# A change to a kernel

A Trainium2 kernel in raw Bass. Each change is traced through the code before it is run; then its result is given, and at the end why.

## The inputs

From the reference program:

~~~python
D_MODEL = 1024
BATCH = 1
SEQ = 256
DEPTH = 2
EPS = 1e-6
ROPE_THETA = 10000.0
NEG_INF = -1e30
D_FF = 2816
N_BRANCH = 3
MIX_WIDTH = 512
MLA_HEADS = 8
MLA_Q_RANK = 256
MLA_KV_RANK = 128
MLA_NOPE = 64
MLA_ROPE = 32
MLA_V = 64
MLA_QK = MLA_NOPE + MLA_ROPE
ATTN_BLOCK_Q = 128
GDN_HEADS = 4
GDN_DK = 128
GDN_DV = 128
GDN_CONV = 4
GDN_CHUNK = 64
MOBA_HEADS = 8
MOBA_DH = 64
MOBA_BLOCK = 256
MOBA_TOPK = 3
MOBA_QCHUNK = 64
IN_SPLITS = (
    MLA_Q_RANK,
    MLA_KV_RANK,
    MLA_ROPE,
    GDN_HEADS * GDN_DK,
    GDN_HEADS * GDN_DK,
    GDN_HEADS * GDN_DV,
    GDN_HEADS,
    GDN_HEADS,
    GDN_HEADS * GDN_DV,
    3 * MOBA_HEADS * MOBA_DH,
    N_BRANCH * D_MODEL,
)
D_IN = sum(IN_SPLITS)
SC_GROUPS = 8
SC_WIDTH = 512
SC_WIDTH_CONV = 3
CF_GROUPS = 8
CF_WIDTH = 512
CF_WIDTH_CONV = 31
EV_IN = 3 * SC_WIDTH + 2 * CF_WIDTH
EV_OUT_IN = SC_WIDTH + CF_WIDTH
LRU_HEADS = 8
LRU_WIDTH = 512
LRU_BLOCK = LRU_WIDTH // LRU_HEADS
LRU_CONV = 4
LRU_C = 8.0
def setup_inputs(seed=0):
    out = dict(first_inputs(seed))
    for name, value in second_inputs(seed + 1).items():
        if name != "x":
            out[name + "_2"] = value
    return out
def setup_inputs(seed=0):
    import zlib
    import numpy as np
    out = dict(_drawn_inputs(seed))
    spreads = {}
    factors = {'ffa_norm': 2.938,
     'mla_cq_norm': 8.0,
     'mla_ckv_norm': 8.0,
     'mla_q_norm': 8.0,
     'mla_k_norm': 8.0,
     'gdn_out_norm': 4.845,
     'moba_q_norm': 8.0,
     'moba_k_norm': 8.0,
     'ffb_norm': 3.761,
     'ev_cf_conv_b_2': 20.542,
     'ev_cf_ln_g_2': 21.388,
     'ev_cf_ln_b_2': 64.0,
     'od_lru_conv_b_2': 200.0,
     'od_lru_ba_2': 200.0,
     'od_lru_bx_2': 200.0,
     'od_q_norm_g_2': 143.672,
     'od_k_norm_g_2': 154.743,
     'ffn_conv_b_2': 64.0,
     'mix_norm_g_2': 2.86,
     'ffn_norm_g_2': 8.0,
     'od_lru_wa_2': 47.504,
     'od_lru_wx_2': 29.104,
     'od_lru_lam_2': 48.304,
     'od_lru_conv_w_2': 8.0}
    for name, (base, spread) in spreads.items():
        noise = np.random.default_rng([zlib.crc32(name.encode()), seed]).standard_normal(out[name].shape)
        drawn = base * np.exp(spread * noise) if base else spread * noise
        out[name] = jnp.asarray(drawn.astype(out[name].dtype))
    for name, factor in factors.items():
        out[name] = (out[name] * factor).astype(out[name].dtype)
    return out
~~~

## The kernel

This version passes the check below. Parts that the changes do not touch are left out, as marked.

~~~python
from contextlib import ExitStack
import numpy as np
import concourse.bass as bass
from concourse import mybir
F32 = mybir.dt.float32
F32R = mybir.dt.float32r
ACT = mybir.ActivationFunctionType
ALU = mybir.AluOpType
AX = mybir.AxisListType
PART = 128
TOK = 256
TT = TOK // PART
DM = 1024
KC = DM // PART
FF = 2816
FT = FF // PART
DEPTH = 2
EPS = 1e-6
NEG = -1e30
UC = 1024
RAW = 3
SLOTS = 6
AHEAD = SLOTS - 1
WARM = 16
MH, MD = 8, 64
LH, LN, LR, LV = 8, 64, 32, 64
LD = LN + LR
QR, KVR = 256, 128
GH, GD, GK = 4, 128, 4
CFK, SCK = 31, 3
TAP_STEP = 4
TAP_ROWS = PART // TAP_STEP
TAP_GROUPS = -(-CFK // TAP_STEP)
UPAD = TOK + TAP_STEP * TAP_GROUPS
USPAN = UPAD - TAP_STEP
DG, DH, DD = 3, 4, 64
DW = DG * DH * DD
# ... lines 38 to 43 stand in the diff
MIX_NORMS = (1, 4)
SUM_NORMS = tuple(sorted(FFN_NORMS + MIX_NORMS))
FFN_UNITS = (("ffa", 0), ("ffb", 0), ("ffa", 1), ("ffb", 1), ("ffn", 0), ("ffn", 1))
RAW_MIXES = (0, 1)
def plan():
    at, n = {}, 0
    def run(name, count):
        nonlocal n
        at[name] = n
        n += count
    for l in range(DEPTH):
        run(("ffa", l), 3 * FT)
        run(("small", l), 4)
        run(("gdn", l), 12)
        run(("z", l), 4)
        run(("moba", l), 12)
        run(("gates_a", l), 8)
        run(("gates_b", l), 8)
        run(("up", l), 3)
        run(("gates_c", l), 8)
        run(("branch", l), 12)
        run(("out", l), 8)
# ... lines 66 to 77 left out
def order():
    seq, pos = [], {}
    def take(name, units):
        pos[name] = len(seq)
        seq.extend(units)
# ... lines 83 to 130 left out
CONST, N_CONST = columns(
    [("ident", 128), ("tri", 128), ("id64", 64), ("m0", 64), ("m0t", 64), ("mt", (LEVELS - 2) * 64), ("causal", 128),
     ("cosm", TT * 32), ("sinm", TT * 32), ("cosl", TT * 16), ("sinl", TT * 16), ("rows", TAP_ROWS)])
LATE, N_LATE = columns([("dneg", 9 * 128), ("wa", 512), ("wx", 512)])
def constants():
    out, late = np.zeros((PART, N_CONST), np.float32), np.zeros((PART, N_LATE), np.float32)
# ... lines 137 to 142 left out
    put("rows", (i % TAP_ROWS == np.arange(TAP_ROWS)[None, :]).astype(np.float32))
# ... lines 144 to 172 left out
class Events:
    def __init__(self, sem, steps):
        self.sem, self.steps, self.done = sem, {s: n for n, s in enumerate(steps)}, 0
# ... lines 176 to 197 left out
def build(nc, stream, params, consts, late_in, x_in, out):
    with ExitStack() as ctx:
        def sb(name, shape, dt=F32):
            return ctx.enter_context(nc.sbuf_tensor(name, shape, dt))
        def sem(name):
            return ctx.enter_context(nc.semaphore(name))
        raw = sb("raw", [PART, RAW, UC])
        w_hi = sb("w_hi", [PART, SLOTS, UC], F32R)
        w_lo = sb("w_lo", [PART, SLOTS, UC], F32R)
        x = sb("x", [PART, KC, TOK])
        tmp = sb("tmp", [PART, KC, TOK])
        a_both = sb("a_both", [PART, 20, 2, TOK], F32R)
        a_hi, a_lo = a_both[:, :, 0, :], a_both[:, :, 1, :]
        par = sb("par", [PART, N_HALVED + N_WHOLE])
        con = sb("con", [PART, N_CONST])
        ones = sb("ones", [PART, PART])
        nhalf = sb("nhalf", [PART, 64])
        sc = sb("sc", [PART, 512])
        diag = sb("diag", [PART, TOK])
        gates = sb("gates", [PART, 24, TOK])
        arena = sb("arena", [PART, 13184])
        ps = ctx.enter_context(nc.psum_tensor("ps", [PART, 8, 512], F32))
# ... lines 220 to 225 left out
        consts_loaded = sem("consts_loaded")
        sq_sum, rrow_ready, gs_ready = sem("sq_sum"), sem("rrow_ready"), sem("gs_ready")
        lo_copied, gu_added = sem("lo_copied"), sem("gu_added")
        xg_hi, xg_ready = sem("xg_hi"), sem("xg_ready")
        x_ready, sq_ready, stat_ready, var_ready = sem("x_ready"), sem("sq_ready"), sem("stat_ready"), sem("var_ready")
        rs_ready, diag_ready, bc_ready = sem("rs_ready"), sem("diag_ready"), sem("bc_ready")
        hn_ready, h_hi_ready, h_ready = sem("hn_ready"), sem("h_hi_ready"), sem("h_ready")
        gate_act, gu_ready, gu_hi_ready, gu_split = sem("gate_act"), sem("gu_ready"), sem("gu_hi_ready"), sem("gu_split")
        conv_in, conv_used = sem("conv_in"), sem("conv_used")
        dve_chain, act_chain, pool_chain = sem("dve_chain"), sem("act_chain"), sem("pool_chain")
        loop_chain = sem("loop_chain")
        cb_ready, conv_ready, silu_th = sem("cb_ready"), sem("conv_ready"), sem("silu_th")
        z_th, zs_ready, m_ready, gate_evac = sem("z_th"), sem("zs_ready"), sem("m_ready"), sem("gate_evac")
        scores_ready, nmax_ready, exp_done, p_ready = sem("scores_ready"), sem("nmax_ready"), sem("exp_done"), sem("p_ready")
        pt_ps, pt_ready, o_ready, o_hi, o_split = sem("pt_ps"), sem("pt_ready"), sem("o_ready"), sem("o_hi"), sem("o_split")
        merge_read, mix_ready, mix_hi, mix_split = sem("merge_read"), sem("mix_ready"), sem("mix_hi"), sem("mix_split")
        pe_ev = [Events(sem("pe_step"), PE_STEPS)]
        dve_ev = [Events(sem("dve_step"), DVE_STEPS)]
        act_ev = [Events(sem("act_step"), ACT_STEPS)]
        pool_ev = [Events(sem("pool_step"), POOL_STEPS)]
        PE, DV, AC, PO = pe_ev[0], dve_ev[0], act_ev[0], pool_ev[0]
        PE2, DV2 = Events(sem("pe_step2"), PE2_STEPS), Events(sem("dve_step2"), DVE2_STEPS)
# ... lines 248 to 254 stand in the diff
        d_scores, d_nmax, d_exp, d_p = sem("d_scores"), sem("d_nmax"), sem("d_exp"), sem("d_p")
        d_ptps, d_pt, d_o, d_hi, d_lo = sem("d_ptps"), sem("d_pt"), sem("d_o"), sem("d_hi"), sem("d_lo")
        def before(t):
            return t - sum(n < t for n in FFN_NORMS)
        def wide_tiles(F):
            return (FT - 3) * (F // FT) + F % FT - 1
        def gate_at(l, i):
            return POS["gates", l] + i if i < EARLY_GATES else POS["late_gates", l] + i - EARLY_GATES
        def fill_at(l, fill):
            kind, i = fill
            return gate_at(l, i) if kind == "g" else POS["branch_gdn", l] + i
        def pair_stats(p):
            return [sc[:, 448 + 16 * p + 4 * i:452 + 16 * p + 4 * i] for i in range(4)]
        def half(name, i=0, n=1):
            lo, _ = HALVED[name]
            return par[:, lo + i:lo + i + n]
        def whole(name, i=0, n=1):
            lo, _ = WHOLE[name]
            return par[:, N_HALVED + lo + i:N_HALVED + lo + i + n]
        def const(name, i=0, n=None):
            lo, hi = CONST[name]
            return con[:, lo + i:(hi if n is None else lo + i + n)]
# ... lines 277 to 281 left out
        def over(ap, n):
            return ap.unsqueeze(2).broadcast_to([PART, ap.shape[1], n])
        def each(ap, n):
            return ap.unsqueeze(1).broadcast_to([PART, n, ap.shape[1]])
# ... lines 286 to 331 left out
        msum, mB = reg(4096, 4, 512), reg(0, 2, 512)
        gh2 = reg(1536, 2, TOK)
        gus = reg(2048, 2, 512)
        rrow = reg(3072, TOK)
        ssum = reg(3328, 2, TOK)
        glo = reg(3840, 2, TOK)
        F2 = 2 * DEPTH * FT
        gflat = gates[:, :, :].rearrange("p a b -> p (a b)")
        late = gflat[:, 0:N_LATE]
        dneg = late[:, 0:9 * 128].rearrange("p (a b) -> p a b", b=3 * 128)
        gr = lambda lo, *d: (gflat[:, lo:lo + int(np.prod(d))] if len(d) == 1 else
                             gflat[:, lo:lo + int(np.prod(d))].rearrange("p (a b) -> p a b", b=d[-1]))
        ub = reg(0, 4, UPAD)
        cf = reg(1152, 4, TOK)
        cx = reg(2176, 4, TOK + SCK - 1)
        csb = reg(3208, 4, TOK)
        ysc = reg(4232, 4, TOK)
        o2 = reg(5256, 8, TOK)
        lnth = reg(7304, 4, TOK)
        ur = reg(8328, 4 * TAP_STEP, USPAN)
        er, er2 = tmp[:, 4, :], tmp[:, 5, :]
        ev_pair = [reg(4232 + 512 * i, 512) for i in range(2)]
# ... lines 354 to 359 stand in the diff
        qkv = reg(3088, TT, 3 * DW)
        Pd = [reg(7696, 3, 384), reg(8848, 3, 384)]
        PTd = [reg(10000, 3, 384), reg(11152, 3, 384)]
        dsq = {"k": reg(10000, TT, DW), "q": reg(10000 + 2 * DW, TT, DW)}
        dil = {"k": qkv[:, :, DW:2 * DW], "q": qkv[:, :, 0:DW]}
        dss = {"k": sc[:, 352:376], "q": sc[:, 376:400]}
        drs = {"k": sc[:, 400:424], "q": sc[:, 424:448]}
        dgain = sc[:, 448:449]
        qTd, kTd = reg(0, 6, TOK), reg(1536, 6, TOK)
        orow = tmp[:, 0, :]
        thr, thi, aa = gr(2200, 4, TOK), gr(3224, 4, TOK), gr(4248, 4, TOK)
        tqb, gin = tmp[:, 0:4, :], tmp[:, 4:8, :]
        block = ctx.enter_context(nc.Block())
        @block.sync
        def _(sp):
            g0 = N_HALVED + WHOLE["ffa", 0][0]
            sp.dma_start(par[:, g0:g0 + KC], params[:, g0:g0 + KC]).then_inc(gain_loaded, 16)
            for i in range(2):
                sp.dma_start(x[:, 2 * i:2 * i + 2, :], x_in[:, 2 * i:2 * i + 2, :]).then_inc(x_loaded[i], 16)
            sp.dma_start(raw[:, 1, :], stream[1]).then_inc(raw_loaded[1], 16)
            sp.dma_start(raw[:, 2, :], stream[2]).then_inc(raw_loaded[2], 16)
            def load(u):
                sp.wait_ge(split_ready, u - RAW + 1)
                sp.dma_start(raw[:, u % RAW, :], stream[STREAM[u]]).then_inc(raw_loaded[u % RAW], 16)
            def load_ffn(n0):
                for u in range(max(n0, RAW), n0 + 4):
                    load(u)
                if n0 == 0:
                    sp.dma_start(con[:], consts).then_inc(consts_loaded, 16)
                with sp.Fori(0, FT - 2) as r:
                    for i, shift in enumerate((1, 1, -2)):
                        u = n0 + 4 + i
                        sp.wait_ge(split_ready, 3 * r + u - RAW + 1)
                        sp.dma_start(raw[:, u % RAW, :], stream[bass.ds(3 * r + u + shift, 1)].rearrange("o p n -> (o p) n")
                                     ).then_inc(raw_loaded[u % RAW], 16)
# ... lines 395 to 405 stand in the diff
                load_ffn(n0)
# ... lines 407 to 413 stand in the diff
                sp.dma_start(out[:, c, :], x[:, c, :]).then_inc(stored, 16)
            sp.wait_ge(stored, 16 * KC)
            sp.wait_ge(late_loaded, 16)
        @block.scalar
        def _(act):
            chain = [0]
            def link(ins):
                chain[0] += 1
                ins.then_inc(act_chain, 1)
                act.wait_ge(act_chain, chain[0])
            def split(u, j=0):
                if u >= UNITS:
                    return
                act.wait_ge(raw_loaded[u % RAW], 16 * (u // RAW + 1 + 2 * j))
                if u >= SLOTS:
                    act.wait_ge(unit_used, u - SLOTS + 1 + 6 * j)
                nc.scalar.activation(w_hi[:, u % SLOTS, :], raw[:, u % RAW, :], ACT.Copy).then_inc(hi_ready, 1)
            def norm(t):
                for c in range(KC):
                    act.wait_ge(x_ready, 8 * (t - 1) + c + 1)
                    nc.scalar.activation(tmp[:, c, :], x[:, c, :], ACT.Square).then_inc(sq_ready, 1)
                for c in range(KC):
# ... lines 436 to 544 left out
            def attention(l, kind, chunk, scale, rs=None):
                n0 = 8 * l + 4 * kind
                for j in range(4):
                    for f in FILLS[kind][j][0]:
# ... lines 549 to 554 left out
                    f, = FILLS[kind][j][1]
# ... lines 556 to 561 left out
                f = LAST_FILL[kind]
# ... lines 563 to 565 left out
            def mixer(l):
# ... lines 567 to 616 left out
                def moba_split(*units):
                    for i in units:
# ... lines 619 to 722 left out
                    v = ps[0:LD, b:b + 2, :].rearrange("p b (h t) -> p (b h) t", t=TOK)
                    if gain is None:
                        nc.scalar.activation(o, v, ACT.Copy).then_inc(*AC.sig(l, name))
                    else:
                        nc.scalar.activation(o, v, ACT.Copy, scale=gain).then_inc(*AC.sig(l, name))
                attention(l, 1, 8, None, sc[:, 192:208])
                for dp in range(4):
                    split(POS["branch_mla", l] + dp + AHEAD)
                    if dp:
                        mix_high(l, dp - 1)
                mix_high(l, 3)
                for k in range(KC):
                    split(POS["out", l] + k + AHEAD)
            def mix_high(l, dp):
                act.wait_ge(mix_ready, 4 * l + dp + 1)
                nc.scalar.activation(a_hi[:, 2 * dp:2 * dp + 2, :], msum[:, dp, :].rearrange("p (a b) -> p a b", b=TOK), ACT.Copy).then_inc(mix_hi, 1)
            def current_tap(F, p, j=0):
                lo = HALVED["fconv", (F - F2) // FT][0] + 4 * ((F - F2) % FT)
                w = par[:, lo + 2:lo + 3] if isinstance(j, int) else par[:, bass.ds(lo + 2 + 8 * j, 1)]
                b = par[:, lo + 3:lo + 4] if isinstance(j, int) else par[:, bass.ds(lo + 3 + 8 * j, 1)]
                act.wait_ge(gs_ready, F + 1 + 2 * j)
                nc.scalar.activation(gh2[:, p, :], gus[:, p, 0:TOK], ACT.Identity, scale=w, bias=b).then_inc(conv_in, 1)
# ... lines 745 to 754 stand in the diff
                        e = nc.scalar.activation(cf[:, i, :], bank(2 + p, (i % 2) * TOK, (i % 2 + 1) * TOK), ACT.Identity,
                                                 scale=0.5, bias=whole("cfbias", i))
                    e.then_inc(*AC2.sig(0, f"cf{p}"))
                for i in range(4):
                    u = n0 + 8 + 2 * i
                    if i < 3:
                        split(u + AHEAD)
                    if i in (1, 2):
                        conv_out(i - 1)
                    split(u + 1 + AHEAD)
                    if i == 2:
                        split(u + 2 + AHEAD)
                        for p in range(2):
                            act.wait_ge(*DV2.at(0, f"cen{p}"))
                            nc.scalar.activation(flat(tmp[:, 2 * p:2 * p + 2, :]), flat(cf[:, 2 * p:2 * p + 2, :]), ACT.Square
                                                 ).then_inc(*AC2.sig(0, f"lnsq{p}"))
                b0, e0 = n0 + 16, POS["ev_out"]
                split(b0 + AHEAD)
                split(b0 + 1 + AHEAD)
                def ysc_high(q):
                    act.wait_ge(b_read, q + 1)
                    nc.scalar.activation(a_hi[:, 8 + 2 * q:10 + 2 * q, :], o2[:, 2 * q:2 * q + 2, :], ACT.Copy).then_inc(*AC2.sig(0, f"ysc_hi{q}"))
# ... lines 777 to 791 left out
            def odd():
# ... lines 793 to 802 left out
                def dil_split(*units):
                    for i in units:
# ... lines 805 to 893 left out
            for l in range(DEPTH):
# ... lines 895 to 900 left out
                if l:
                    lo, hi = HALVED["cfconv"]
                    for j in range(TAP_STEP):
                        act.dma_start(wrep[TAP_ROWS * j:TAP_ROWS * (j + 1), :, :],
                                      params[:, lo:hi].rearrange("(q c) n -> c q n", c=TAP_ROWS)).then_inc(taps_loaded, 16)
                ffn(POS["ffb", l], F); F += FT
            for i, mix in enumerate((even, odd)):
# ... lines 908 to 918 left out
        def _(pool):
# ... lines 920 to 954 left out
            n_taps = 4 * TAP_STEP * TAP_GROUPS
            pool.wait_ge(mix_ready, 4 * DEPTH)
            nc.gpsimd.memset(wcomp, 0.0).then_inc(taps_set, 1)
            pool.wait_ge(taps_loaded, 16 * TAP_STEP)
            pool.wait_ge(taps_set, 1)
            for j in range(TAP_STEP):
                r, m = slice(TAP_ROWS * j, TAP_ROWS * (j + 1)), len(range(j, CFK, TAP_STEP))
                for i in range(4):
                    o = wcomp[r, TAP_STEP * TAP_GROUPS * i:TAP_STEP * TAP_GROUPS * (i + 1)].rearrange("p (q g) -> p q g", g=TAP_GROUPS)
                    nc.gpsimd.tensor_copy(o[:, :, 0:m], wrep[r, :, CFK * i + j:CFK * (i + 1):TAP_STEP]).then_inc(taps_set, 1)
            pool.wait_ge(taps_set, 1 + 4 * TAP_STEP)
            for c in range(4):
                part = slice(n_taps // 4 * c, n_taps // 4 * (c + 1))
                nc.gpsimd.tensor_tensor(wtap[:, part, :], each(const("rows"), n_taps // 4), over(wcomp[:, part], TAP_ROWS), ALU.mult
# ... lines 969 to 979 left out
        def _(dve):
# ... lines 981 to 991 left out
            def split(u, j=0):
                if u >= UNITS:
                    return
                dve.wait_ge(hi_ready, u + 1 + 6 * j)
                V.tensor_tensor(w_lo[:, u % SLOTS, :], raw[:, u % RAW, :], w_hi[:, u % SLOTS, :], ALU.subtract
                                ).then_inc(split_ready, 1)
            def update(t, units, factor, gain=None, mixer=None):
                for c in range(KC):
                    if c < KC - 2:
                        dve.wait_ge(bank_done, 3 * (t - 1) + c // 2 + 1)
                    else:
                        dve.wait_ge(unit_used, units)
                    V.scalar_tensor_tensor(x[:, c, :], bank(c // 2, (c % 2) * TOK, (c % 2 + 1) * TOK), factor, x[:, c, :],
                                           ALU.mult, ALU.add).then_inc(x_ready, 1)
                    if mixer is not None and c >= 2:
                        mixer_low(mixer, t, c - 2)
                if gain:
                    for c in range(KC):
                        gained_low(t, c, gain)
                    square_sums(t)
            def square_sums(t):
                dve.wait_ge(sq_ready, 8 * t + 8)
                link(V.tensor_tensor(tmp[:, 0:4, :], tmp[:, 0:4, :], tmp[:, 4:8, :], ALU.add))
                V.tensor_tensor(ssum, tmp[:, 0:2, :], tmp[:, 2:4, :], ALU.add).then_inc(sq_sum, 1)
            def variance(t, b=6):
# ... lines 1017 to 1026 stand in the diff
                    dve.wait_ge(gain_loaded, 16)
                    dve.wait_ge(x_loaded[c // 2], 16)
                else:
                    dve.wait_ge(x_ready, 8 * (t - 1) + c + 1)
                V.scalar_tensor_tensor(a_lo[:, c, :], x[:, c, :], whole(gain, c), a_hi[:, c, :], ALU.mult, ALU.subtract
                                       ).then_inc(h_ready, 1)
            def norm(t, gain):
                variance(t)
                scales(t)
                def low(c):
                    dve.wait_ge(h_hi_ready, 8 * t + c + 1)
                    V.tensor_tensor(a_lo[:, c, :], tmp[:, c, :], a_hi[:, c, :], ALU.subtract).then_inc(h_ready, 1)
                for c in range(KC):
                    V.scalar_tensor_tensor(tmp[:, c, :], x[:, c, :], whole(gain, c), bank(7, 0, TOK), ALU.mult, ALU.mult
                                           ).then_inc(hn_ready, 1)
                    if c >= 2:
                        low(c - 2)
                low(KC - 2)
                low(KC - 1)
            def scaled_narrow(p, u_end):
                dve.wait_ge(unit_used, u_end)
                V.tensor_tensor(gus[:, p, :].rearrange("p (a b) -> p a b", b=TOK), bank(4 + 2 * p).rearrange("p (a b) -> p a b", b=TOK),
# ... lines 1049 to 1058 left out
            def mix_norm(l, t):
# ... lines 1060 to 1065 left out
                scales(t)
# ... lines 1067 to 1092 left out
            def ffn(n0, F0, t, conv=False):
# ... lines 1094 to 1128 left out
                scales(t)
# ... lines 1130 to 1163 left out
            def score_max(g, scale, rs=None):
# ... lines 1165 to 1167 left out
                link(V.tensor_tensor(v, v, const("causal").unsqueeze(1).unsqueeze(1).broadcast_to([PART, 2, 2, 128]), ALU.add))
# ... lines 1169 to 1202 left out
            def attention(l, kind, chunk, scale, rs=None):
                n0 = 8 * l + 4 * kind
                if kind:
                    score_max(n0, scale, rs)
                for j in range(4):
                    first, (second,) = FILLS[kind][j]
                    if j < 3:
                        normalise(n0 + j)
                    if j or kind:
                        for f in first:
                            split(fill_at(l, f) + AHEAD)
                    if kind == 0 and j == 0:
# ... lines 1215 to 1217 left out
                    if kind == 0 and j == 0:
# ... lines 1219 to 1222 left out
                    if kind == 0 and j == 2:
                        normalise(n0 + 3)
                    if kind == 0 and j in (1, 2):
                        rope_tables(l, j)
                    if kind and j:
# ... lines 1228 to 1230 left out
                    if kind and j == 2:
                        normalise(n0 + 3)
                    if kind:
                        merge(l, 2 * j)
                o_low(n0 + 3, chunk + 3)
                split(fill_at(l, LAST_FILL[kind]) + AHEAD)
                if kind:
# ... lines 1238 to 1241 left out
            def rope_tables(l, j):
                for name in (("mlaq", "mlak")[j - 1],):
                    gain = whole((name, l), LN, LR).rearrange("p (s d) -> p s d", s=2).unsqueeze(1).broadcast_to([PART, TT, 2, 16])
                    for o, tab in zip(tabs[name], ("cosl", "sinl")):
                        n = tick(V.tensor_tensor(o.rearrange("p t (s d) -> p t s d", s=2),
                                                 const(tab).rearrange("p (t d) -> p t d", t=TT).unsqueeze(2).broadcast_to([PART, TT, 2, 16]),
# ... lines 1248 to 1266 left out
            def mixer(l):
# ... lines 1268 to 1283 left out
                beta, sp, g = sc[:, 104:112], sc[:, 232:240], sc[:, 240:248]
                def latents(p):
                    if p < 0:
# ... lines 1287 to 1290 left out
                        log1p(sc[:, 64:72], sp, sc[:, 248:256], sc[:, 256:264], sc[:, 264:272])
                        link(V.scalar_tensor_tensor(sp, sc[:, 32:40], 0.0, sp, ALU.max, ALU.add))
                        ea = sc[:, 56:60]
                        tick(V.scalar_tensor_tensor(g[:, 0:4], sp[:, 0:4], -1.0, ea, ALU.mult, ALU.mult))
                        V.scalar_tensor_tensor(g[:, 4:8], sp[:, 4:8], -1.0, ea, ALU.mult, ALU.mult).then_inc(*DV.sig(l, "g"))
# ... lines 1296 to 1333 left out
                def moba_split(*units):
                    for i in units:
# ... lines 1336 to 1348 left out
                for name in ("mobaq", "mobak"):
                    gain = whole((name, l), 0, MD).rearrange("p (s d) -> p s d", s=2).unsqueeze(1).broadcast_to([PART, TT, 2, 32])
                    for o, tab in zip(mtabs[name], ("cosm", "sinm")):
                        tick(V.tensor_tensor(o.rearrange("p t (s d) -> p t s d", s=2),
                                             const(tab).rearrange("p (t d) -> p t d", t=TT).unsqueeze(2).broadcast_to([PART, TT, 2, 32]),
# ... lines 1354 to 1409 left out
                def moba_step(m):
                    if m == 1:
                        dve.wait_ge(*AC.at(l, "mobasq"))
                        for q, r in enumerate((sA, sB)):
# ... lines 1414 to 1486 left out
                V.tensor_tensor(O, O, over(sc[:, 152:160], 128), ALU.mult).then_inc(*DV.sig(l, "on"))
# ... lines 1488 to 1508 left out
                for o, tab in zip(rP, tabs["mlaq"]):
                    n = tick(V.tensor_tensor(o.rearrange("p (t h d) -> p t h d", t=TT, d=LR), qr, tab.unsqueeze(2).broadcast_to([PART, TT, LH, LR]), ALU.mult))
# ... lines 1511 to 1517 left out
                V.tensor_tensor(kl[:, :, LN:LD].rearrange("p (t h) d -> p t h d", t=TT), kr.unsqueeze(2).broadcast_to([PART, TT, LH, LR]),
                                halves(rk).unsqueeze(3).broadcast_to([PART, TT, LH, LR]), ALU.mult).then_inc(*DV.sig(l, "mlak"))
# ... lines 1520 to 1525 left out
                link(V.tensor_scalar(sc[:, 192:208], sc[:, 192:208], LD ** -0.5, None, ALU.mult))
                attention(l, 1, 8, None, sc[:, 192:208])
                for dp in range(4):
                    split(POS["branch_mla", l] + dp + AHEAD)
                    merge(l, 8 + dp)
                    dve.wait_ge(mix_hi, 4 * l + dp + 1)
                    V.tensor_tensor(a_lo[:, 2 * dp:2 * dp + 2, :], msum[:, dp, :].rearrange("p (a b) -> p a b", b=TOK), a_hi[:, 2 * dp:2 * dp + 2, :],
                                    ALU.subtract).then_inc(mix_split, 1)
                for k in range(KC):
                    split(POS["out", l] + k + AHEAD)
            def taps2(F, p, j=0):
                lo = HALVED["fconv", (F - F2) // FT][0] + 4 * ((F - F2) % FT)
                w = [par[:, lo + k:lo + k + 1] if isinstance(j, int) else par[:, bass.ds(lo + k + 8 * j, 1)] for k in range(2)]
                dve.wait_ge(conv_in, F - F2 + 1 + 2 * j)
                V.scalar_tensor_tensor(gh2[:, p, 1:], gus[:, p, 0:TOK - 1], w[1], gh2[:, p, 1:], ALU.mult, ALU.add
                                       ).then_inc(loop_chain2, 1)
                dve.wait_ge(loop_chain2, F - F2 + 1 + 2 * j)
                V.scalar_tensor_tensor(gh2[:, p, 2:], gus[:, p, 0:TOK - 2], w[0], gh2[:, p, 2:], ALU.mult, ALU.add
                                       ).then_inc(conv_used, 1)
            def gating2(F, p, j=0):
                dve.wait_ge(gate_act, F + 1 + 2 * j)
                V.scalar_tensor_tensor(a2[:, p, :], th2[:, p, :], 1.0, gh2[:, p, :], ALU.add, ALU.mult
# ... lines 1548 to 1559 stand in the diff
                n0 = POS["ev_in"]
# ... lines 1561 to 1574 stand in the diff
                def short_in(i):
                    dve.wait_ge(unit_used, n0 + 10 + 2 * i)
                    b = EV_BANK[4 + i]
                    V.tensor_tensor(csb[:, i, :], bank(b, 0, TOK), er2, ALU.mult).then_inc(sc_copy, 1)
                    dve.wait_ge(sc_copy, i + 1)
                    V.tensor_tensor(cx[:, i, SCK - 1:], csb[:, i, :], bank(b, TOK, 512), ALU.mult
                                    ).then_inc(pair_read, 1)
                n = [0] * 4
                b0, e0 = n0 + 16, POS["ev_out"]
                def short_taps(q):
                    for k in range(SCK):
                        for i in (2 * q, 2 * q + 1):
                            w = whole("scconv", SCK * i + k)
                            if k == 0:
                                dve.wait_ge(pair_read, 5 + i)
                                n[i] = tick(V.tensor_scalar(ysc[:, i, :], cx[:, i, 0:TOK], w, None, ALU.mult))
                            else:
                                need(n[i])
                                n[i] = tick(V.scalar_tensor_tensor(ysc[:, i, :], cx[:, i, k:k + TOK], w, ysc[:, i, :], ALU.mult, ALU.add))
                def short_scaled(q):
                    need(n[2 * q + 1])
                    n[2 * q] = n[2 * q + 1] = tick(V.tensor_tensor(ysc[:, 2 * q:2 * q + 2, :], ysc[:, 2 * q:2 * q + 2, :], each(er, 2), ALU.mult))
# ... lines 1597 to 1637 left out
                dve.wait_ge(*PE2.at(0, "lnbc"))
                for p in range(2):
                    for i in (2 * p, 2 * p + 1):
                        n[i] = tick(V.scalar_tensor_tensor(cf[:, i, :], cf[:, i, :], half("lng", i), bank(4, 0, TOK), ALU.mult, ALU.mult))
                    for i in (2 * p, 2 * p + 1):
                        need(n[i])
                        e = V.tensor_scalar(cf[:, i, :], cf[:, i, :], half("lnb", i), None, ALU.add)
                        if i % 2:
                            e.then_inc(*DV2.sig(0, f"yb{p}"))
                        else:
                            tick(e)
                for p in range(2):
                    dve.wait_ge(*AC2.at(0, f"lnth{p}"))
                    V.scalar_tensor_tensor(flat(o2[:, 4 + 2 * p:6 + 2 * p, :]), flat(lnth[:, 2 * p:2 * p + 2, :]), 1.0,
                                           flat(cf[:, 2 * p:2 * p + 2, :]), ALU.add, ALU.mult).then_inc(*DV2.sig(0, f"o2_{p}"))
                for p in range(2):
                    dve.wait_ge(*AC2.at(0, f"o2_hi{p}"))
                    V.tensor_tensor(a_lo[:, 12 + 2 * p:14 + 2 * p, :], o2[:, 4 + 2 * p:6 + 2 * p, :], a_hi[:, 12 + 2 * p:14 + 2 * p, :],
                                    ALU.subtract).then_inc(*DV2.sig(0, f"o2_lo{p}"))
                for k in range(2, 8):
                    split(POS["ev_out"] + k + AHEAD)
            def odd(t):
# ... lines 1660 to 1666 stand in the diff
                for q in range(4):
                    dve.wait_ge(unit_used, n0 + 2 * q + 2)
                    o = lx[:, 2 * q:2 * q + 2, LK - 1:] if q < 2 else lg[:, 2 * q - 4:2 * q - 2, :]
                    V.tensor_tensor(o, bank(OD_BANK[q]).rearrange("p (a b) -> p a b", b=TOK), each(orow, 2), ALU.mult).then_inc(lru_copy, 1)
                    if q:
                        split(n0 + 2 * q + AHEAD); split(n0 + 2 * q + 1 + AHEAD)
                    if q < 2:
                        dve.wait_ge(lru_copy, q + 1)
                        for k in range(LK):
                            for i in (2 * q, 2 * q + 1):
                                w = whole("lruconv", LK * i + k)
                                if k == 0:
                                    n[i] = tick(V.tensor_scalar(xc[:, i, :], lx[:, i, 0:TOK], w, whole("lrubias", i), ALU.mult, ALU.add))
                                    continue
                                need(n[i])
                                e = V.scalar_tensor_tensor(xc[:, i, :], lx[:, i, k:k + TOK], w, xc[:, i, :], ALU.mult, ALU.add)
                                if (k, i) == (LK - 1, 3):
                                    e.then_inc(*DV2.sig(0, "xc"))
                                else:
                                    n[i] = tick(e)
                d0 = POS["dil_in"]
                split(d0 + AHEAD)
# ... lines 1689 to 1692 left out
                sp = sc[:, 296:300]
                log1p(sc[:, 292:296], sp, sc[:, 248:252], sc[:, 256:260], sc[:, 264:268])
                link(V.scalar_tensor_tensor(sp, sc[:, 284:288], 0.0, sp, ALU.max, ALU.add))
                V.tensor_scalar(sp, sp, -4.0, None, ALU.mult).then_inc(*DV2.sig(0, "sp4"))
# ... lines 1697 to 1802 left out
            for i, (mix, end) in enumerate(((even, POS["ev_out"] + 8), (odd, POS["od_out"] + 6))):
# ... lines 1804 to 1814 left out
        def _(pe):
# ... lines 1816 to 1827 left out
            def ffn_spread(t):
                pe.wait_ge(diag_ready, t + 1)
                mm(bank(5, 0, TOK), ones[:], diag[:]).then_inc(bc_ready, 1)
# ... lines 1831 to 1837 left out
            def mix_spread(t):
                pe.wait_ge(diag_ready, t + 1)
                mm(bank(7, 0, TOK), ones[:], diag[:]).then_inc(bc_ready, 1)
            def norm(t):
# ... lines 1842 to 1848 left out
                mm(bank(7, 0, TOK), ones[:], diag[:]).then_inc(bc_ready, 1)
# ... lines 1850 to 1984 left out
            def attention(l, kind, q, k, v, lead):
                n0 = 8 * l + 4 * kind
# ... lines 1987 to 2002 left out
                def pv(j):
                    g = n0 + j
                    pe.wait_ge(pt_ready, g + 1)
                    if g == n0 and kind == 0:
# ... lines 2007 to 2018 left out
                for j in range(4):
                    for f in FILLS[kind][j][0]:
                        fill(l, f)
                    if j < 3:
                        if kind and j == 1:
# ... lines 2024 to 2026 left out
                    for f in FILLS[kind][j][1]:
                        fill(l, f)
                    pv(j)
                fill(l, LAST_FILL[kind])
            def mixer(l, t):
                ev = lambda s, st: pe.wait_ge(*s.at(l, st))
# ... lines 2033 to 2037 left out
                for i in range(12):
                    if i == 4:
                        ev(DV, "g")
# ... lines 2041 to 2047 left out
                ev(AC, "cn")
                ev(DV, "cumcp")
# ... lines 2050 to 2061 left out
                ev(AC, "gsq")
# ... lines 2063 to 2069 left out
                ev(DV, "c_lo")
                for b in range(8):
                    i = mm(bank(6 + b // 4, 128 * (b % 4), 128 * (b % 4) + 128), sc[:, 240 + b:241 + b].broadcast_to([PART, 128]), const("tri"))
# ... lines 2073 to 2085 left out
                ev(DV, "A")
                blocks(2, lambda o, tt, h: nc.tensor.transpose(o, A[:, 4 * tt + h, :], ident), "AT")
                ev(DV, "gvar")
                blocks(0, lambda o, tt, h: nc.tensor.transpose(o, vT(tt, h), ident), "vtok")
                ev(DV, "Et")
                blocks(6, lambda o, tt, h: nc.tensor.transpose(o, kT(tt, h), ident), "ktok")
                ev(AC, "AT")
                blocks(2, lambda o, tt, h: mm(o, qT(tt, h), kT(tt, h)), "QK")
                ev(DV, "kgd")
                z_unit(0)
                z_unit(1)
                ev(DV, "QK")
                pe.wait_ge(m_ready, 3 * l + 3)
                blocks(4, lambda o, tt, h: nc.tensor.transpose(o, QK[:, 4 * tt + h, :], ident), "QKT")
                ev(DV, "vb")
                ev(DV, "XT0")
# ... lines 2102 to 2106 left out
                for m in range(1, LEVELS - 1):
                    ev(PO, ("ATM", m))
                    if m > 1:
                        ev(DV, ("X", m - 1))
# ... lines 2111 to 2115 left out
                    ev(AC, ("U", m))
                    if m > 1:
                        ev(DV, ("T", m - 1))
                    small(2, lambda o, r, b: mm(o, XTh[r, b, :], U[r, b, :]), ("X", m),
                          halves if m < LEVELS - 2 else halves[0::2])
                    if m == 1:
                        ev(AC, "QKT")
                    small(4, lambda o, r, b: mm(o, U[r, b, :], XTh[r, b, :]), ("T", m))
                m = LEVELS - 1
                ev(DV, ("X", m - 1))
# ... lines 2126 to 2129 left out
                ev(AC, ("U", m))
                ev(DV, ("T", m - 1))
# ... lines 2132 to 2134 left out
                ev(DV, ("T", LEVELS - 1))
# ... lines 2136 to 2139 left out
                ev(DV, "vn0")
                four(3, lambda o, h: mm(o, kgd[:, h, :], VN[:, h, :]), "S1")
                ev(AC, "wT")
                four(2, lambda o, h: mm(o, QKT[:, h, :], VN[:, h, :]), "ob0")
                gate_unit(l, 5)
                ev(DV, "S1")
# ... lines 2146 to 2153 left out
                ev(DV, "mobaqk")
                ev(AC, "O0")
                moba_turn(1, "mobakT")
                ev(DV, "vn1")
                four(0, lambda o, h: mm(o, QKT[:, 4 + h, :], VN[:, 4 + h, :]), "ob1")
                gate_unit(l, 6)
                ev(DV, "O1")
                moba_turn(0, "mobaT")
                gate_unit(l, 7)
                def state_turn():
                    ev(DV, "on")
# ... lines 2165 to 2169 left out
                ev(AC, "mobaT")
# ... lines 2171 to 2176 left out
                ev(DV, "c_lo")
# ... lines 2178 to 2208 left out
                ev(AC, "qcopy")
                gate_unit(l, EARLY_GATES + 1)
                ev(DV, "qrope")
                turned("qT0", ql, 4, 0)
                ev(AC, "vcopy")
                turned("qT1", ql, 2, 4)
                ev(DV, "mlak")
                turned("kT0", kl, 0, 0)
                gate_unit(l, EARLY_GATES + 2)
                ev(AC, "kT0")
                attention(l, 1, lambda n: qTl[:, n, :], lambda n: kTl[:, n, :], lambda tt, n: vl[:, tt, 64 * n:64 * n + 64],
                          (lambda: gate_unit(l, EARLY_GATES + 3), lambda: turned("kT1", kl, 4, 4)))
                pe.wait_ge(o_split, 8 * l + 8)
                for dp in range(4):
                    branch_unit(l, 8 + dp)
                for k in range(KC):
                    pe.wait_ge(mix_split, 4 * l + k // 2 + 1)
                    km(POS["out", l] + k, k, k == 0, k == KC - 1)
            def even(t):
                n0 = POS["ev_in"]
                def pair_unit(i):
                    b = EV_BANK[i]
                    if i >= 5:
                        pe.wait_ge(pair_read, i - 2)
                    if i == 0:
                        fm_pair(n0, b, t)
                        return
                    for q in range(2):
# ... lines 2237 to 2243 stand in the diff
                            for q in range(TAP_STEP):
                                b, r = TAP_STEP * i + q, slice(TAP_ROWS * q, TAP_ROWS * (q + 1))
                                e = mm(ps[r, 2 + p, (i % 2) * TOK:(i % 2 + 1) * TOK], wtap[:, TAP_GROUPS * b + g, :],
                                       ur[:, b, TAP_STEP * g:TAP_STEP * g + TOK], start=(g == 0 and i % 2 == 0),
                                       stop=(g == TAP_GROUPS - 1), skip_group_check=True)
                    e.then_inc(*PE2.sig(0, f"cf{p}"))
                def b_unit(i):
                    pe.wait_ge(pair_read, 6)
                    fm(n0 + 16 + i, bank(6 + i // 2, (i % 2) * TOK, (i % 2 + 1) * TOK))
                for i in range(5):
                    pair_unit(i)
                pe.wait_ge(taps_set, 5 + 4 * TAP_STEP)
                conv(0)
                pair_unit(5)
                conv(1)
                pair_unit(6)
                for i in range(4):
                    pe.wait_ge(*AC2.at(0, f"cf{i // 2}"))
                    e = mm(bank(4, 0, TOK), ones[:], cf[:, i, :], start=(i == 0), stop=(i == 3))
                e.then_inc(*PE2.sig(0, "mean"))
                pair_unit(7)
                for c in range(4):
# ... lines 2266 to 2276 left out
                pe.wait_ge(pair_read, 8)
# ... lines 2278 to 2385 left out
            for i, mix in enumerate((even, odd)):
# ... lines 2387 to 2390 left out
def kernel(**inputs):
# ... lines 2392 to 2394 left out
    stream = np.zeros((UNITS, PART, UC), np.float32)
# ... lines 2396 to 2442 left out
    params = np.zeros((PART, N_HALVED + N_WHOLE), np.float32)
# ... lines 2444 to 2482 left out
    args = [nc.dram_tensor(k, v.shape, F32, kind="ExternalInput").ap() for k, v in arrays.items()]
    args.append(nc.dram_tensor("out", (PART, KC, TOK), F32, kind="ExternalOutput").ap())
# ... lines 2485 to 2487 left out
~~~

## The check

Each version is built for the chip and then run in the instruction-level simulator with its race detector on. The run must end, and the outputs must be finite and agree with the reference within bounds. A version can fail by a data race, a semaphore race, a deadlock, NaN or inf, wrong values, a read of memory that it has not written, or a refusal by the build. The simulator fills memory that was never written with NaN and refuses most reads of bytes that still belong to an earlier tile.

## Change 1, to the kernel above

~~~diff
--- before.py
+++ after.py
@@ -38,6 +38,7 @@
 LK = 4
 SMALL = QR + KVR + LR + 2 * GH
 LEVELS = 7
+EV_SPLITS = ((0, 1, 2), (3, 4), (5, 6), (7,))
 OD_BANK = (4, 6, 7, 0)
 EV_BANK = (4, 6, 7, 0, 1, 7, 0, 1)
 FFN_NORMS = (0, 2, 3, 5, 6, 7, 8, 9)
@@ -248,7 +249,7 @@
         AC2, PO2 = Events(sem("act_step2"), ACT2_STEPS), Events(sem("pool_step2"), POOL2_STEPS)
         late_loaded, loop_chain2 = sem("late_loaded"), sem("loop_chain2")
         taps_loaded, taps_set = sem("taps_loaded"), sem("taps_set")
-        u_spread = [sem(f"u_spread{i}") for i in range(2)]
+        u_stored, u_spread = sem("u_stored"), [sem(f"u_spread{i}") for i in range(2)]
         ev_scaled = sem("ev_scaled")
         cf_th, sc_copy, pair_read, b_read = sem("cf_th"), sem("sc_copy"), sem("pair_read"), sem("b_read")
         lru_copy, dil_copy = sem("lru_copy"), sem("dil_copy")
@@ -354,6 +355,7 @@
         wtap = gr(0, 4 * TAP_STEP * TAP_GROUPS, TAP_ROWS)
         wrep = gr(4096, TAP_STEP, 4 * CFK)
         wcomp = gr(4592, 4 * TAP_STEP * TAP_GROUPS)
+        upad = nc.dram_tensor("upad", (4 * PART, UPAD), F32, kind="Internal").ap()
         lx = reg(0, 4, TOK + LK - 1)
         lg = reg(1040, 4, TOK)
         xc = reg(2064, 4, TOK)
@@ -395,11 +397,11 @@
                 for u in range(n0 + 3 * FT - 2, n0 + 3 * FT):
                     load(u)
             def spread_u(p):
-                sp.wait_ge(pair_read, 2 * p + 2)
+                sp.wait_ge(u_stored, 16 * (p + 1))
                 for j in range(TAP_STEP):
-                    for q in range(TAP_STEP):
-                        sp.dma_start(ur[TAP_ROWS * j:TAP_ROWS * (j + 1), 8 * p + q:8 * p + 8:TAP_STEP, :],
-                                     ub[TAP_ROWS * q:TAP_ROWS * (q + 1), 2 * p:2 * p + 2, j:j + USPAN]).then_inc(u_spread[p], 16)
+                    sp.dma_start(ur[TAP_ROWS * j:TAP_ROWS * (j + 1), 8 * p:8 * p + 8, :],
+                                 upad.rearrange("(b c) s -> c b s", c=TAP_ROWS)[:, 8 * p:8 * p + 8, j:j + USPAN]
+                                 ).then_inc(u_spread[p], 16)
             ev = POS["ev_in"]
             starts = sorted(POS[k] for k in FFN_UNITS)
             for n0, end in zip(starts, starts[1:] + [UNITS]):
@@ -407,7 +409,7 @@
                 for u in range(n0 + 3 * FT, end):
                     load(u)
                     for p in range(2):
-                        if u == ev + 11 + 4 * p:
+                        if u == ev + 13 + 4 * p:
                             spread_u(p)
             for c in range(KC):
                 sp.wait_ge(x_ready, 8 * (NORMS - 1) + c + 1)
@@ -745,10 +747,18 @@
             def even():
                 n0 = POS["ev_in"]
                 split(n0 - 1 + AHEAD)
-                for i in range(4):
-                    split(n0 + 2 * i + AHEAD); split(n0 + 2 * i + 1 + AHEAD)
+                def store_u(p):
+                    act.wait_ge(pair_read, 2 * p + 2)
+                    act.dma_start(upad.rearrange("(i p) s -> p i s", p=PART)[:, 2 * p:2 * p + 2, :], ub[:, 2 * p:2 * p + 2, :]
+                                  ).then_inc(u_stored, 16)
+                for i, units in enumerate(EV_SPLITS):
+                    if i == 2:
+                        store_u(0)
+                    for k in units:
+                        split(n0 + k + AHEAD)
                     act.wait_ge(ev_scaled, i + 1)
                     nc.scalar.activation(lnth[:, i, :], ev_pair[i % 2][:, TOK:512], ACT.Tanh, scale=0.5).then_inc(cf_th, 1)
+                store_u(1)
                 def conv_out(p):
                     act.wait_ge(*PE2.at(0, f"cf{p}"))
                     for i in (2 * p, 2 * p + 1):
@@ -1017,10 +1027,12 @@
                 dve.wait_ge(stat_ready, t + 1)
                 V.tensor_scalar(sc[:, 2:4], bank(b, 0, 2), 1.0 / DM, EPS, ALU.mult, ALU.add).then_inc(var_ready, 1)
             def scales(t):
+                diagonals(t)
+                dve.wait_ge(bc_ready, t + 1)
+            def diagonals(t):
                 dve.wait_ge(rs_ready, t + 1)
                 V.tensor_scalar(diag[:, 0:128], ident, sc[:, 4:5], None, ALU.mult)
                 V.tensor_scalar(diag[:, 128:256], ident, sc[:, 5:6], None, ALU.mult).then_inc(diag_ready, 1)
-                dve.wait_ge(bc_ready, t + 1)
             def gained_low(t, c, gain):
                 dve.wait_ge(h_hi_ready, 8 * t + c + 1)
                 if t == 0:
@@ -1548,12 +1560,15 @@
                                        ).then_inc(loop_chain, 1)
                 dve.wait_ge(loop_chain, F + 1 + 2 * j)
                 V.tensor_tensor(gu2[:, p, :], a2[:, p, :], gus[:, p, TOK:512], ALU.mult).then_inc(gu_ready, 1)
-            def token_factors(t, n0, rr):
+            def token_factors(t, n0, rr, early):
                 split(n0 - 1 + AHEAD)
                 split(n0 + AHEAD)
                 variance(t, 5)
                 split(n0 + 1 + AHEAD)
-                scales(t)
+                diagonals(t)
+                if early:
+                    split(n0 + 2 + AHEAD)
+                dve.wait_ge(bc_ready, t + 1)
                 V.tensor_copy(rr, bank(5, 0, TOK)).then_inc(rrow_ready, 1)
                 dve.wait_ge(rrow_ready, FFN_NORMS.index(t) + 1)
             def even(t):
@@ -1561,14 +1576,15 @@
                 tick(V.memset(ub[:, :, 0:CFK - 1], 0.0))
                 tick(V.memset(ub[:, :, TOK + CFK - 1:], 0.0))
                 tick(V.memset(cx[:, :, 0:SCK - 1], 0.0))
-                token_factors(t, n0, er)
+                token_factors(t, n0, er, True)
                 link(V.tensor_tensor(er2, er, er, ALU.mult))
                 for i in range(4):
                     dve.wait_ge(unit_used, n0 + 2 * i + 2)
                     V.tensor_tensor(ev_pair[i % 2].rearrange("p (a b) -> p a b", b=TOK),
                                     bank(EV_BANK[i]).rearrange("p (a b) -> p a b", b=TOK), each(er, 2), ALU.mult).then_inc(ev_scaled, 1)
                     if i:
-                        split(n0 + 2 * i + AHEAD); split(n0 + 2 * i + 1 + AHEAD)
+                        for k in EV_SPLITS[i]:
+                            split(n0 + k + AHEAD)
                     dve.wait_ge(cf_th, i + 1)
                     V.scalar_tensor_tensor(ub[:, i, CFK - 1:TOK + CFK - 1], lnth[:, i, :], 1.0, ev_pair[i % 2][:, 0:TOK], ALU.add, ALU.mult
                                            ).then_inc(pair_read, 1)
@@ -1660,7 +1676,7 @@
                 n0 = POS["lru_in"]
                 link(V.memset(lx[:, :, 0:LK - 1], 0.0))
                 V.tensor_scalar(sc[:, 284:288], whole("lam", 0, 4), -1.0, None, ALU.mult).then_inc(*DV2.sig(0, "lamz"))
-                token_factors(t, n0, orow)
+                token_factors(t, n0, orow, False)
                 V.tensor_tensor(diag[:, 0:DD], whole("dilq", 0, DD), whole("dilk", 0, DD), ALU.mult)
                 V.tensor_tensor(diag[:, DD:2 * DD], whole("dilq", 0, DD), whole("dilk", 0, DD), ALU.mult).then_inc(*DV2.sig(0, "dg"))
                 n = [0] * 4
@@ -2237,7 +2253,7 @@
                         fm(n0 + 2 * i + q, bank(b, q * TOK, (q + 1) * TOK), middle=None if i > 1 else
                            (lambda: ffn_stat(t)) if q == 0 else (lambda: ffn_spread(t)))
                 def conv(p):
-                    pe.wait_ge(u_spread[p], 16 * TAP_STEP ** 2)
+                    pe.wait_ge(u_spread[p], 16 * TAP_STEP)
                     pe.wait_ge(pair_read, 4)
                     for i in (2 * p, 2 * p + 1):
                         for g in range(TAP_GROUPS):
~~~

### Trace

1. Hunks in order.
 - `EV_SPLITS` groups units 0..7 as (0,1,2),(3,4),(5,6),(7).
 - New semaphore `u_stored`, one for both halves; `u_spread` stays a pair.
 - New DRAM tensor `upad`, (512, UPAD).
 - `spread_u(p)` on sync waits `u_stored` instead of `pair_read` and issues 4 DMAs from `upad` instead of 16 from `ub`.
 - The spread points move from ev+11, ev+15 to ev+13, ev+17.
 - Scalar `even` gains `store_u(p)` and takes its splits by `EV_SPLITS`.
 - `scales` is cut into `diagonals` plus the `bc_ready` wait.
 - `token_factors` gains `early`; vector `even` follows `EV_SPLITS`; `odd` passes False.
 - PE `conv` waits for 16·4 on `u_spread[p]`.

2. Shapes and mapping. TAP_GROUPS = ceil(31/4) = 8, UPAD = 256+32 = 288, USPAN = 284. The store writes `upad` row 128i+p from `ub[p, i, :]`, all 288 columns. The load's `(b c)` with c=32 reads row 32b+c; b = 4i+q gives row 128i+32q+c, which is partition 32q+c of tile i. The old code put `ub[32q.., 2p:2p+2]` at blocks 8p+q and 8p+4+q, the same mapping. For p=0, blocks 0..7 are rows 0..255, exactly the first store; for p=1, rows 256..511. Columns j:j+284 reach 287 at j=3, inside the row.

3. Are all 288 columns written? Memsets cover 0..29 and 286..287, and the multiply writes 30..285. They come before the two `pair_read` increments that `act.wait_ge(pair_read, 2 * p + 2)` requires, the same producer count that sync awaited before. No hole.

4. Split order on both engines. Scalar does n0-1; 0,1,2; 3,4; 5,6; 7 (each + AHEAD). Vector does n0-1, n0, n0+1, early n0+2 in `token_factors`, nothing at i=0, then 3,4; 5,6; 7. The sequences agree, so `hi_ready` counts name the same units. `odd` keeps its old order.

5. Could the early split deadlock? Unit n0+7 on scalar needs `unit_used` n0+2, which is pair 0 finished. PE's pair 0 precedes the `ffn_stat` and `ffn_spread` middles, which sit in pair 1. Vector issues `diagonals` before waiting on `hi_ready` for n0+7, so `ffn_spread`'s `diag_ready` is already on its way, and `bc_ready` follows. Slot n0+7 mod 6 is the slot of unit n0+1, already consumed. No cycle.

6. Middle trips. At i=1 scalar splits n0+8, n0+9 (needs `unit_used` n0+3, n0+4: pair 1), then awaits `ev_scaled` 2, which vector increments before its own splits. At i=2 `store_u(0)` awaits `pair_read` 2; vector reaches it after `cf_th` 2, already issued by scalar at i=1. At i=3 scalar needs `unit_used` n0+7 for unit n0+12, in pair 3. `store_u(1)` awaits `pair_read` 4, reached after `cf_th` 4. These advance.

7. Sync progress. `load(ev+13)` waits `split_ready` ev+11, i.e. units through ev+10, supplied by vector i=2. Then sync waits `u_stored` 16; `store_u(0)` is issued earlier on scalar. `load(ev+17)` needs units through ev+14, whose scalar splits follow `store_u(1)` and need `unit_used` n0+9, pair 4, before `conv(0)`. The vector side of those splits is left out. `pair_unit(4)` precedes `conv(1)`, so units 13 and 14 do not need `conv(1)`. No cycle shows in the printed lines.

8. The count on `u_stored`. Two DMAs increment it by 16: store 0 and store 1. Sync's first wait is `sp.wait_ge(u_stored, 16)`, meant for store 0 alone. Can increments of store 1 arrive before store 0 is complete? The Trainium skill (DMA: Bandwidth & Descriptors) states that a DMA's 16 are separate per-engine increments, that completion is not FIFO per issuing engine, and that two DMAs in flight on one semaphore can pass a wait meant for the first. It asks for one semaphore per in-flight slot.

9. Is store 1 perhaps held until store 0 has landed? Scalar between the two issues: splits n0+10, n0+11 (i=2), an `ev_scaled` 3 wait, split n0+12 (i=3), an `ev_scaled` 4 wait, then `pair_read` 4. None waits on `u_stored`. An indirect path would need something after sync's wait of 16. Sync reaches `spread_u(0)` only after issuing `load(ev+13)`; the latest unit scalar splits before store 1 is n0+7+5 = n0+12, loaded before that. So `raw_loaded` for n0+12 gives no order. `unit_used` up to n0+7 is pair 3 on PE, and `pe.wait_ge(u_spread[p], ...)` comes only after pair 4. `pair_read` 4 comes from vector, which in trips 2 and 3 waits on `unit_used`, `hi_ready` and `cf_th`, none behind the spread. So nothing orders store 1 after the wait of 16 or after store 0's completion.

10. Consequence. `u_stored` may read, say, 12 from store 0 and 4 from store 1, and sync passes 16 with some of rows 0..255 not landed. The value-based wait can be met by increments of different DMAs. The lapse between the issues is microseconds of compute, so the values may well come out right on a given run, yet the missing order does not depend on timing. The neighbouring code separates such cases: `x_loaded[i]`, `raw_loaded[u % RAW]` and `u_spread[p]` are split per slot, while `stored` and `taps_loaded` are awaited only at their totals.

11. Remaining places. PE's total of 64 on `u_spread[p]` equals 4 DMAs of 16 on a per-half semaphore, awaited only at the total. The second wait, 32, is the full total of `u_stored` and is sound. `ub` is not written again in the printed part of `even` after `pair_read` 4; `lx` reuses that range in `odd`, far behind the convolutions. The DMA patterns put partitions in dim 0 on the SBUF side, with contiguous runs of 284 or 288 floats.

12. Weighing. Mapping, coverage, split order and progress hold in the printed lines. The fault met is the shared `u_stored`: the wait for 16 can be met by increments of both stores, with no order between the second store and that wait. A race on rows of `upad` is its consequence; the semaphore itself is the first thing a detector should name. The forecast is a semaphore race.

Verdict before the run: it fails with a semaphore race (chance of passing: 10 in 100).

### Result

The version failed with a semaphore race.

~~~text
SemaphoreRace: Activation (I-2592) increments semaphore 176:u_stored from 16 to 32 and is not ordered after SP (I-593)'s wait for it >= 16, which can be met by Activation (I-2577) (incremented it to 16) and also by this update: on hardware the wait may pass after either.
~~~

## Trying a fix

Steps 8 and 9 found this fault: I-2577 is `store_u(0)`'s DMA, I-2592 that of `store_u(1)`, and SP's I-593 is `spread_u(0)`'s wait for 16 on `u_stored`. Each half needs its own semaphore, as `u_spread` has; that keeps both stores free to overlap.

~~~diff
--- before.py
+++ after.py
@@ -250,5 +250,5 @@
         late_loaded, loop_chain2 = sem("late_loaded"), sem("loop_chain2")
         taps_loaded, taps_set = sem("taps_loaded"), sem("taps_set")
-        u_stored, u_spread = sem("u_stored"), [sem(f"u_spread{i}") for i in range(2)]
+        u_stored, u_spread = [sem(f"u_stored{i}") for i in range(2)], [sem(f"u_spread{i}") for i in range(2)]
         ev_scaled = sem("ev_scaled")
         cf_th, sc_copy, pair_read, b_read = sem("cf_th"), sem("sc_copy"), sem("pair_read"), sem("b_read")
@@ -398,5 +398,5 @@
                     load(u)
             def spread_u(p):
-                sp.wait_ge(u_stored, 16 * (p + 1))
+                sp.wait_ge(u_stored[p], 16)
                 for j in range(TAP_STEP):
                     sp.dma_start(ur[TAP_ROWS * j:TAP_ROWS * (j + 1), 8 * p:8 * p + 8, :],
@@ -751,5 +751,5 @@
                     act.wait_ge(pair_read, 2 * p + 2)
                     act.dma_start(upad.rearrange("(i p) s -> p i s", p=PART)[:, 2 * p:2 * p + 2, :], ub[:, 2 * p:2 * p + 2, :]
-                                  ).then_inc(u_stored, 16)
+                                  ).then_inc(u_stored[p], 16)
                 for i, units in enumerate(EV_SPLITS):
                     if i == 2:
~~~

Each `u_stored[p]` receives one DMA's 16 and is awaited at that full total, so no other increment can meet either wait. Order of issue and data mapping stay as they were. One more semaphore is allocated; the named one was number 176 of 256, which probably leaves room. What remains is a second fault hidden behind the first, in left-out lines of the split order or in the DRAM write and read through `upad`. Chance of passing: 88 in 100.

The patched version passed the check.

The run confirms that with one semaphore per half the race detector is quiet, the run ends and the values agree; it was not run on a chip. The patch cures the fault: each wait of 16 is now the full total of one store's semaphore. It adds no order between the stores and gives up no overlap or part of the change, only one more semaphore. The printed lines show no other place to mend.

## Why change 1 failed

The message reports the breach of a rule whose ground the DMA page of the Trainium skill gives: an increment that a wait did not count, but by which the wait can also be met, is safe only when ordered after that wait, or after the increments which it counted. Before the change sync waited on `pair_read`, raised by one in-order engine, and `u_spread[p]` was awaited only at its total.

By the DMA page a chip could be harmed too, with `spread_u(0)` reading stale rows of `upad`; likely rare, as compute separates the stores.

The trace in hindsight. The forecast of a semaphore race was right, and for the real cause: steps 8 and 9 decided it.

Step 9 is right that "`raw_loaded` for n0+12 gives no order": unit n0+12 is loaded before `load(ev+13)`, hence before the spread.

Step 5's slot claim recounts: n0+7 and n0+1 differ by 6, equal to `SLOTS`. Step 7 rested partly on left-out vector lines; the patched version keeps that order, and its pass bears out progress, the mapping of step 2 and the coverage of step 3 in the simulator.

To carry over. When a change makes one semaphore count two DMAs and an earlier wait asks for the first one's share, check that something orders the second DMA after that wait or after the first DMA's completion; otherwise add such an order or give each DMA its own semaphore.
